# A change to a kernel

A Trainium2 kernel in Tile. Each change is traced through the code before it is run; then its result is given, and at the end why.

## The inputs

From the reference program:

~~~python
D_MODEL = 1024
BATCH = 1
SEQ = 512
DEPTH = 2
HEAD_DIM = 64
ROPE_DIM = HEAD_DIM // 4
ROPE_THETA = 500000.0
Q_BLOCK = 128
FOX_HEADS = D_MODEL // (2 * HEAD_DIM)
NSA_HEADS = D_MODEL // (2 * HEAD_DIM)
NSA_KV_GROUPS = 2
NSA_HPG = NSA_HEADS // NSA_KV_GROUPS
CMP_BLOCK = 32
CMP_STRIDE = 16
CMP_HIDDEN = 2 * HEAD_DIM
SLC_BLOCK = 64
SLC_TOPK = 16
WINDOW = 512
DIFF_HEADS = D_MODEL // (2 * HEAD_DIM)
MEM_TOKENS = 256
MEM_HEADS = 4
D_FF = 256 * math.ceil(8 * D_MODEL / 3 / 256)
N_EVEN = (DEPTH + 1) // 2
N_ODD = DEPTH // 2
RMS_EPS = 1e-6
FOX_W = FOX_HEADS * HEAD_DIM
NSA_W = NSA_HEADS * HEAD_DIM
NSA_KV_W = NSA_KV_GROUPS * HEAD_DIM
EVEN_SPLITS = (FOX_W, FOX_W, FOX_W, FOX_HEADS, NSA_W) + (NSA_KV_W,) * 6 + (3 * NSA_HEADS,)
EVEN_IN = sum(EVEN_SPLITS)
MIX_W = FOX_W + NSA_W
DIFF_QK_W = DIFF_HEADS * 2 * HEAD_DIM
DIFF_V_W = DIFF_HEADS * 2 * HEAD_DIM
ODD_IN = 2 * DIFF_QK_W + DIFF_V_W
MEM_W = MEM_HEADS * HEAD_DIM
~~~

The reference program's inputs, by name, type and shape:

~~~text
x: float32 [1, 512, 1024]
mem: float32 [1, 256, 1024]
positions: int32 [1, 512]
sandwich_g: float32 [2, 6, 1024]
mem_norm_g: float32 [2, 1024]
ev_w_in: float32 [1, 1024, 2848]
ev_fox_fbias: float32 [1, 8]
ev_cmp_pos_k: float32 [1, 32, 64]
ev_cmp_w1_k: float32 [1, 2048, 128]
ev_cmp_w2_k: float32 [1, 128, 64]
ev_cmp_pos_v: float32 [1, 32, 64]
ev_cmp_w1_v: float32 [1, 2048, 128]
ev_cmp_w2_v: float32 [1, 128, 64]
ev_w_out: float32 [1, 1024, 1024]
od_w_in: float32 [1, 1024, 3072]
od_lambda: float32 [1, 4, 64]
od_subln_g: float32 [1, 128]
od_w_out: float32 [1, 1024, 1024]
ca_wq: float32 [2, 1024, 256]
ca_wk: float32 [2, 1024, 256]
ca_wv: float32 [2, 1024, 256]
ca_wo: float32 [2, 256, 1024]
ffn_wg: float32 [2, 1024, 2816]
ffn_wu: float32 [2, 1024, 2816]
ffn_wd: float32 [2, 2816, 1024]
~~~

## The kernel

This version passes the check below. Parts that the changes do not touch are left out, as marked.

~~~python
import heapq
import math
from contextlib import ExitStack
import numpy as np
import concourse.bass as bass
import concourse.tile as tile
from concourse import mybir
from concourse.masks import make_identity
from concourse._compat import with_exitstack
F32 = mybir.dt.float32
F32R = mybir.dt.float32r
I32 = mybir.dt.int32
# ... lines 13 to 15 left out
PSUM = bass.MemoryType.PSUM
P = 128
T = 512
NT = T // P
D = 1024
KO = D // P
H = 8
DH = 64
# ... lines 24 to 26 left out
MEM = 256
NMB = MEM // P
NC_CMP = 31
# ... lines 30 to 45 stand in the diff
    backs = []
    for front, back in parts:
        front()
        backs.append(back)
        if len(backs) > n:
            backs.pop(0)()
        yield
    for b in backs:
        b()
    yield
def drain(g):
    for _ in g:
        pass
# ... lines 59 to 74 left out
        self.ops, self.seen, self.tags, self.caps, self.rows = [], {}, {}, {}, {}
# ... lines 76 to 78 left out
    def tile(self, pool, shape, dtype, tag, bufs):
        t = pool.tile(shape, dtype, tag=tag, name=tag, bufs=bufs)
        self.tags[t[:].tensor.name] = tag
        self.caps[tag] = bufs
        self.rows[t[:].tensor.name] = t[:].ap[0][0]
        return t
    def region(self, ap):
        dims = list(ap.ap)
        step, np_ = dims[0]
        row = self.rows.get(ap.tensor.name, step)
# ... lines 89 to 108 left out
            if ap.space == bass.MemoryType.DRAM and not str(ap.tensor.name).startswith("xsave"):
# ... lines 110 to 112 left out
                op["tiles"].add(name)
# ... lines 114 to 134 left out
        for _, k in list(ap.ap)[1:]:
# ... lines 136 to 170 left out
        ops = self.ops
# ... lines 172 to 179 left out
        for _ in range(self.ROUNDS):
# ... lines 181 to 188 left out
        self.span, self.at, self.fin, out = best[:4]
        return out
    def backward(self, run):
        span, at, fin, out, reuse = run
        ops, n = self.ops, len(self.ops)
# ... lines 194 to 201 left out
        ready = {e: [] for e in engines}
# ... lines 203 to 234 left out
        ops, eng, succ = self.ops, self.eng, self.succ
# ... lines 236 to 239 left out
            for t in o["tiles"]:
# ... lines 241 to 251 left out
            for t in o["tiles"]:
                start.setdefault(t, i)
                final[t] = i
        last = {}
        ready = {e: [] for e in ("tensor", "vector", "scalar", "gpsimd", "sync")}
# ... lines 257 to 260 left out
        at, ends = [0.0] * n, [0.0] * n
# ... lines 262 to 265 left out
            want = [t for t in ops[i]["tiles"] if t not in held]
# ... lines 267 to 318 left out
                    for t in ops[i]["tiles"]:
# ... lines 320 to 373 left out
class Trunk:
    def __init__(self, ctx, tc, a, out):
# ... lines 376 to 378 left out
        self.ps = ctx.enter_context(tc.tile_pool(name="ps", bufs=1, space=PSUM))
        self.pool_lo = False
        self.banks = {"mm": 2, "s": 3, "t": 2, "o": 1}
    def bank(self, tag):
        return self.nc.tile(self.ps, [P, 512], F32, "ps_" + tag, self.banks[tag])
    def tile(self, shape, dtype, tag, bufs=1):
        return self.nc.tile(self.sb, shape, dtype, tag, bufs)
    def mm(self, ps, L, R, first, last):
        (lh, ll), (rh, rl) = L, R
        mmul = self.nc.tensor.matmul
        mmul(ps, lh, rh, start=first, stop=False)
# ... lines 390 to 396 stand in the diff
        for dst, src in pieces:
            nc.sync.dma_start(dst(raw), src)
        if where is None:
            hi, lo = [self.tile([P, 1024], F32R, "w" + k, 4) for k in ("hi", "lo")]
        else:
            hi, lo = where()
        nc.scalar.activation(hi[:, :n], raw[:, :n], AF.Copy)
        (nc.gpsimd if self.pool_lo else nc.vector).tensor_sub(lo[:, :n], raw[:, :n], hi[:, :n].bitcast(F32))
        return hi, lo
    def w_cols(self, w, c0, nko, cols, ko0, where=None):
        src = w.rearrange("(ko p) c -> p ko c", p=P)[:, ko0:ko0 + nko, c0:c0 + cols]
        n = nko * cols
        hl = self.wunit([(lambda r: r[:, :n].rearrange("p (k c) -> p k c", c=cols), src)], n, where)
        return [t[:, :n].rearrange("p (k c) -> p k c", c=cols) for t in hl]
    def w_group(self, w, c0, cols, where=None):
        per = 1024 // cols
        units = [self.w_cols(w, c0, min(per, KO - k), cols, k, where) for k in range(0, KO, per)]
        return lambda ko: tuple(t[:, ko % per, :] for t in units[ko // per])
    def w_rows(self, w, c0, cols, k0, k1):
        per = 1024 // cols
        units = [self.w_cols(w, c0, min(per, k1 - k), cols, k) for k in range(k0, k1, per)]
        return lambda ko: tuple(t[:, (ko - k0) % per, :] for t in units[(ko - k0) // per])
    def split(self, hi, lo, src, scale=None):
        nc = self.nc
        if scale is None:
            nc.scalar.activation(hi, src, AF.Copy)
            nc.vector.tensor_sub(lo, src, hi.bitcast(F32))
        else:
            nc.scalar.activation(hi, src, AF.Copy, scale=scale)
            nc.vector.scalar_tensor_tensor(lo, src, scale, hi.bitcast(F32), op0=ALU.mult, op1=ALU.subtract)
    def gain(self, row):
        g = self.unit(F32)
        self.nc.sync.dma_start(g, row.to_broadcast([P, D]))
        return g
    def ptile(self, dtype=F32):
        return self.tile([P, 512], dtype, "p", 6)
    def qtile(self, dtype=F32):
        return self.tile([P, 512], dtype, "q", 4)
    def col(self, n=1, tag="c", bufs=16):
        return self.tile([P, n], F32, f"{tag}{n}", bufs)
# ... lines 437 to 443 left out
    def norm_T(self, src, g, dst, tb, ring="t"):
# ... lines 445 to 454 left out
    def hT_tiles(self):
        return [self.tile([P, KO, T], F32R, f"hT{k}") for k in ("hi", "lo")]
    def post_norm(self, ys, g, x, tb):
        nc = self.nc
        r = self.rstd(ys)
        for i in range(2):
            s = slice(i * 512, (i + 1) * 512)
            h = ys[i] if ys[i].space != PSUM else self.qtile()
            nc.vector.scalar_tensor_tensor(h, ys[i], r, g[:, s], op0=ALU.mult, op1=ALU.mult)
            (nc.vector if i else nc.gpsimd).tensor_add(x[tb][:, s], x[tb][:, s], h)
# ... lines 465 to 472 stand in the diff
        wf = self.w_group(w, c0, P)
        ps = self.bank("mm")
        for ko in range(KO):
            self.mm(ps, wf(ko), (hT[0][:, ko, :], hT[1][:, ko, :]), ko == 0, ko == KO - 1)
        return ps
    def proj_tok(self, wf, cols, hT, tb, tag="mm", ko=range(KO)):
        ps = self.bank(tag)
        s = slice(tb * P, (tb + 1) * P)
        for k in ko:
            self.mm(ps[:, :cols], (hT[0][:, k, s], hT[1][:, k, s]), wf(k), k == ko[0], k == ko[-1])
        return ps
    def rope(self, t, nh, tb, wid=DH):
# ... lines 485 to 494 left out
    def softmax_rows(self, sps, W, qb):
        nc = self.nc
        e, c = self.ptile(), self.col(4)
        mn, sm, r = [c[:, i:i + 1] for i in range(3)]
        nc.vector.tensor_tensor_reduce(e[:, :W], sps[:, :W], self.mask[:, 512 - W:512], op0=ALU.add, op1=ALU.min,
                                       scale=1.0, scalar=3.0e38, accum_out=mn)
# ... lines 501 to 528 stand in the diff
                                compare_op=ALU.is_ge, fill=BIG, base=0, channel_multiplier=1)
        pos_i = self.tile([P, NT], I32, "pos_i")
# ... lines 531 to 569 left out
        self.junk = self.tile([P, 512], F32, "junk")
# ... lines 571 to 574 left out
    def mem_kv(self, l, box):
# ... lines 576 to 578 left out
        units = []
        for k0 in range(0, KO, 2):
# ... lines 581 to 584 left out
        wf = lambda ko: tuple(t[:, ko % 2, :] for t in units[ko // 2])
        kT = self.unit().rearrange("p (i c m) -> p i c m", i=2, c=2)
        V = self.unit().rearrange("p (i b c) -> p i b c", i=2, b=2)
        box += [kT, V]
        for mb in range(NMB):
# ... lines 590 to 599 left out
            pt = self.bank("mm")
            for c in range(2):
                nc.tensor.transpose(pt[:, c * P:(c + 1) * P], t[:, c * P:(c + 1) * P], self.ident)
            s = slice(mb * P, (mb + 1) * P)
            self.split(kT[:, 0, :, s], kT[:, 1, :, s], pt[:, :MEM].rearrange("p (c m) -> p c m", m=P))
            yield
# ... lines 606 to 614 stand in the diff
        ch = [self.unit().rearrange("p (k c) -> p k c", c=P) for _ in range(2)]
        self.norm_T(self.xhalves(x, tb), c["g"][1], ch, 0)
        yield
        ps = self.proj_tok(c["wq"], MEM, ch, 0, "s")
        t = self.qtile()
        nc.scalar.activation(t[:, :MEM], ps[:, :MEM], AF.Copy, scale=-0.125)
        pt = self.bank("t")
# ... lines 622 to 627 left out
        for j in range(2):
# ... lines 629 to 636 left out
            for k in range(2):
                s = slice(k * MEM, (k + 1) * MEM)
                nc.scalar.activation(e[:, s], sps[:, s], AF.Exp, bias=mn[:, k:k + 1], scale=-1.0,
                                     accum_out=sm[:, k:k + 1])
            nc.vector.reciprocal(r, sm)
            for k in range(2):
                s = slice(k * MEM, (k + 1) * MEM)
# ... lines 644 to 657 stand in the diff
                s = slice(n * P, (n + 1) * P)
                hc = slice(h * DH, (h + 1) * DH)
                self.mm(ops[:DH, h * P:(h + 1) * P], (V[:, 0, mb, hc], V[:, 1, mb, hc]), (PT[0][:, s], PT[1][:, s]),
                        mb == 0, mb == NMB - 1)
        st = self.ptile()
# ... lines 663 to 676 left out
        yield
        if c["hT"] is None:
# ... lines 679 to 690 stand in the diff
            for tb in range(NT):
# ... lines 692 to 722 stand in the diff
        groups[-1].append(NCH - 1)
# ... lines 724 to 740 left out
        where = self.pt_tiles
# ... lines 742 to 773 left out
    def mixer0(self, x0):
        nc, a = self.nc, self.a
        w = a["ev_w_in"][0]
        wr = w.rearrange("(ko p) c -> p ko c", p=P)
# ... lines 778 to 784 stand in the diff
            v = lambda r, nk=nk: r[:, :nk * 288].rearrange("p (k c) -> p k c", c=288)
            hl = self.wunit([(lambda r, v=v: v(r)[:, :, 0:128], wr[:, k0:k0 + nk, 2440:2568]),
                             (lambda r, v=v: v(r)[:, :, 128:280], wr[:, k0:k0 + nk, 2696:2848]),
                             (lambda r, v=v: v(r)[:, :, 280:288], wr[:, k0:k0 + nk, 1536:1544])], nk * 288)
            units.append([v(t) for t in hl])
        wf = lambda ko: tuple(t[:, ko % 3, :] for t in units[ko // 3])
        self.norm_T(self.xhalves(x0, 0), g, hT, 0)
        for tb in range(NT):
            if tb < 3:
# ... lines 794 to 801 stand in the diff
            v = lambda r: r.rearrange("p (k c) -> p k c", c=512)
            hl = self.wunit([(lambda r, v=v: v(r)[:, :, 0:384], wr[:, k0:k0 + 2, 2056:2440]),
                             (lambda r, v=v: v(r)[:, :, 384:512], wr[:, k0:k0 + 2, 2568:2696])], 1024)
# ... lines 805 to 807 left out
        for tb in range(NT):
# ... lines 809 to 813 left out
            def back(t=t, tb=tb):
                pt = self.bank("mm")
# ... lines 816 to 825 stand in the diff
        gates = self.tile([P, NT, 24], F32, "gates")
# ... lines 827 to 841 stand in the diff
            q, k = slot(), slot()
            fox[p] = q, k
            self.split(q[:, 0:512], q[:, 512:1024], self.proj_T(w, p * P, hT), -0.125)
            yield
            self.split(k[:, 0:512], k[:, 512:1024], self.proj_T(w, 512 + p * P, hT))
            yield
        def fox_units(p):
# ... lines 849 to 856 stand in the diff
                        W = (qb + 1) * P
                        qs = slice(qb * P, W)
                        sps = self.bank("s")
                        self.mm(sps[:, :W], (q[b, qs], q[b, 512 + qb * P:512 + W]),
                                (k[b, 0:W], k[b, 512:512 + W]), True, False)
                        nc.tensor.matmul(sps[:, :W], augq[ar, h // 4, qs], augk[ar, h // 4, 0:W],
                                         start=False, stop=True)
# ... lines 864 to 919 stand in the diff
                nc.vector.tensor_tensor(e3, s3, cmask[:, qb, :][:, None, :].to_broadcast([P, 4, 32]), op=ALU.add)
                mn, sm, r = self.col(4), self.col(4), self.col(4)
                nc.vector.tensor_reduce(mn, e3, axis=AX.X, op=ALU.min)
                nc.vector.tensor_tensor(e3, mn[:, :, None].to_broadcast([P, 4, 32]), e3, op=ALU.subtract)
# ... lines 924 to 932 stand in the diff
                pt = self.bank("t")
# ... lines 934 to 995 stand in the diff
        nc.gpsimd.memset(m, 0.0)
        for qb in range(NT):
            nc.gpsimd.affine_select(out=m[:, qb, :], in_=m[:, qb, :], pattern=[[-16, 32]], compare_op=ALU.is_ge,
                                    fill=BIG, base=qb * P - 31, channel_multiplier=1)
# ... lines 1000 to 1004 left out
    def forget(self, lg):
# ... lines 1006 to 1037 left out
        for tb in range(NT):
# ... lines 1039 to 1047 left out
                nc.sync.dma_start(aug[0][i::32, f, :].bitcast(F32), cn[4 * f:4 * f + 4, i, :].bitcast(F32))
                nc.sync.dma_start(aug[1][2 + i::32, f, :].bitcast(F32), cc[4 * f:4 * f + 4, i, :].bitcast(F32))
# ... lines 1050 to 1058 stand in the diff
            pt = self.bank("t")
            nc.tensor.transpose(pt[:, 0:16], pos[0:16, :], self.ident[0:16, 0:16])
            Y = [t[:, :544].rearrange("p (r c) -> p r c", c=68) for t in self.pt_tiles()]
# ... lines 1062 to 1092 left out
                nc.sync.dma_start(w2[:, c, :], a[f"ev_cmp_w2_{kind}"][0])
            ps = self.bank("o")
# ... lines 1095 to 1110 stand in the diff
        slot = self.unit
        nlam, subg = self.lam()
        g = None
        box = {}
# ... lines 1115 to 1121 stand in the diff
            self.split(v[0][:, tb, :], v[1][:, tb, :], ps[:, :256])
        def proj_qk(hp, wf, tb, i):
            t2 = box[hp][1 + i]
            ps = self.proj_tok(wf, 256, hT, tb)
            t = self.qtile()
            nc.scalar.activation(t[:, :256], ps[:, :256], AF.Copy, scale=(-0.125, 1.0)[i])
            self.rope(t[:, :256], 4, tb)
            def back():
# ... lines 1130 to 1137 stand in the diff
        wv = lambda hp: self.w_group(w, 2048 + hp * 256, 256)
        wqk = lambda hp, i: self.w_group(w, i * 1024 + hp * 256, 256)
        def proj(hp):
            load(hp)
            wf = wv(hp)
            for tb in range(NT):
                proj_v(hp, wf, tb)
                yield
            for i in range(2):
                wf = wqk(hp, i)
                for tb in range(NT):
                    proj_qk(hp, wf, tb, i)
                    yield
            late.pop()()
        late = []
        first = None
        for tb in blocks:
# ... lines 1155 to 1165 left out
        proj_qk(0, first[1], NT - 1, 0)
        wf = wqk(0, 1)
        for tb in range(NT):
# ... lines 1169 to 1237 stand in the diff
        subg = self.tile([P, 1], F32, "subg")
        nc.sync.dma_start(subg, a["od_subln_g"].rearrange("o p -> p o"))
        nc.vector.tensor_scalar(subg, subg, 1.0 - LAM_INIT, None, op0=ALU.mult)
# ... lines 1241 to 1244 left out
        pv = pr[:, 0:128].rearrange("p (a d) -> p a d", d=DH)
        nc.vector.tensor_mul(pv, lv[:, :, 0, :], lv[:, :, 1, :])
        nc.vector.tensor_reduce(s, pv, axis=AX.X, op=ALU.add)
# ... lines 1248 to 1250 left out
        return nlam, subg
    def run(self):
        nc, a, tc = self.nc, self.a, self.tc
# ... lines 1254 to 1264 stand in the diff
    def load_x(self, src):
        x = [self.xtile() for _ in range(NT)]
        for tb in range(NT):
            self.nc.sync.dma_start(x[tb], src[tb * P:(tb + 1) * P, :])
        return x
# ... lines 1270 to 1276 left out
def kernel(**inputs):
# ... lines 1278 to 1284 left out
    for name in _INS:
        a = _np.ascontiguousarray(inputs[name])
        arrays[f"in_{name}_dram"] = a
        args.append(nc.dram_tensor(f"in_{name}_dram", a.shape, _mybir.dt.from_np(a.dtype), kind="ExternalInput").ap())
    for i, (shape, dtype) in enumerate(_OUTS):
        dt = _mybir.dt.from_np(_np.dtype(dtype))
        args.append(nc.dram_tensor(f"out_{i}_dram", shape, dt, kind="ExternalOutput").ap())
# ... lines 1292 to 1296 left out
~~~

## The check

Each version is built for the chip and then run in the instruction-level simulator with its race detector on. The run must end, and the outputs must be finite and agree with the reference within bounds. A version can fail by a data race, a semaphore race, a deadlock, NaN or inf, wrong values, a read of memory that it has not written, or a refusal by the build. The simulator fills memory that was never written with NaN and refuses most reads of bytes that still belong to an earlier tile. Tile gives a tile its slot at its first write; tiles of one tag take their slots in the order in which the code first writes them, while other ready work may be reordered; a deadlock over slots is found when the kernel is built.

## Change 1, to the kernel above

~~~diff
--- before.py
+++ after.py
@@ -30,16 +30,20 @@
 BIG = 1.0e30
 EPS = 1e-6
 LAM_INIT = 0.8 - 0.6 * math.exp(-0.3 * 1)
-PTS = 384
 SKEW = 3
-KA = 4
+CHAIN_O = "o"
+KA = 6
+ROWS = slice(0, DH), slice(DH, P)
+FILL0, FILL1, STAGE, LATE = 0.0, 1.0, 1.0, 32
 def weave(*streams):
-    live = [[g, 0, n] for g, n in streams]
+    merge(*[(g, [(i + 0.5) / n for i in range(n)]) for g, n in streams])
+def merge(*streams):
+    live = [[g, list(at)] for g, at in streams]
     while live:
-        k = min(range(len(live)), key=lambda i: (live[i][1] + 0.5) / live[i][2])
+        k = min(range(len(live)), key=lambda i: live[i][1][0] if live[i][1] else math.inf)
         try:
             next(live[k][0])
-            live[k][1] += 1
+            del live[k][1][:1]
         except StopIteration:
             live.pop(k)
 def skew(parts, n):
@@ -390,7 +394,7 @@
         mmul(ps, lh, rl, start=False, stop=False)
         mmul(ps, ll, rh, start=False, stop=last)
     def unit(self, dtype=F32R):
-        return self.tile([P, 1024], dtype, "u", 14)
+        return self.tile([P, 1024], dtype, "u", 16)
     def wunit(self, pieces, n, where=None):
         nc = self.nc
         raw = self.tile([P, 1024], F32, "raw", 3)
@@ -465,8 +469,7 @@
     def xtile(self):
         return self.tile([P, D], F32, "x", 4)
     def oS_tiles(self):
-        pairs = [self.xtile() for _ in range(KO // 2)]
-        return [pairs[k // 2][:, k % 2 * T:(k % 2 + 1) * T] for k in range(KO)]
+        return [self.xtile().rearrange("p (b c) -> p b c", b=NT) for _ in range(KO // 2)]
     def xhalves(self, x, tb):
         return [x[tb][:, 0:512], x[tb][:, 512:1024]]
     def proj_T(self, w, c0, hT):
@@ -501,28 +504,38 @@
         nc.scalar.activation(e[:, :W], e[:, :W], AF.Exp, bias=mn, scale=-1.0, accum_out=sm)
         nc.vector.reciprocal(r, sm)
         return e, r
+    def pt_tile(self):
+        return self.tile([P, 1024], F32R, "pt", 4)
     def pt_tiles(self):
-        return [self.tile([P, 3 * PTS + 512], F32R, "pt", 4) for _ in range(2)]
-    def put_PT(self, e, qb, PT):
-        nk = qb + 1
+        return [self.pt_tile(), self.pt_tile()]
+    def put_PT(self, e, qb):
+        n = (qb + 1) * P
         pt = self.bank("t")
-        for kb in range(nk):
+        for kb in range(qb + 1):
             self.nc.tensor.transpose(pt[:, kb * P:(kb + 1) * P], e[:, kb * P:(kb + 1) * P], self.ident)
-        src = pt[:, :nk * P].rearrange("p (a b) -> p a b", b=P)
-        dst = [t.rearrange("p (a b) -> p a b", b=P)[:, qb:qb + 3 * qb + 1:3, :] for t in PT]
-        self.split(dst[0], dst[1], src)
-    def PV(self, ops, PT, V, first, last):
-        for kb in range(4):
-            s = slice(kb * PTS + kb * P, kb * PTS + 512)
-            self.mm(ops[:, kb * P:512], V(kb), (PT[0][:, s], PT[1][:, s]), first and kb == 0, last and kb == 3)
+        t = self.pt_tile()
+        self.split(t[:, 0:n], t[:, 512:512 + n], pt[:, 0:n])
+        return lambda kb: (t[:, kb * P:(kb + 1) * P], t[:, 512 + kb * P:512 + (kb + 1) * P])
+    def PV(self, o, PV, first, last):
+        for i, ((hi, lo), v) in enumerate(PV):
+            both = v.rearrange("p e d -> p (e d)")
+            end = last and i == len(PV) - 1
+            self.nc.tensor.matmul(o, hi, both, start=first and i == 0, stop=False)
+            if end:
+                self.nc.tensor.matmul(o, lo, both, start=False, stop=True)
+            else:
+                self.nc.tensor.matmul(o[:, :DH], lo, v[:, 0, :], start=False, stop=False)
+    def add_parts(self, ops, dst):
+        v = ops.rearrange("p (n e d) -> p n e d", e=2, d=DH)
+        t = self.qtile()[:, 0:256].rearrange("p (n d) -> p n d", d=DH)
+        self.nc.scalar.activation(t, v[:, :, 1, :], AF.Copy)
+        self.nc.vector.tensor_tensor(dst, v[:, :, 0, :], t, op=ALU.add)
     def consts(self):
         nc, a = self.nc, self.a
         self.ident = self.tile([P, P], F32, "ident")
         make_identity(nc, self.ident)
         self.mhalf = self.tile([P, 4], F32, "mhalf")
         nc.gpsimd.memset(self.mhalf, -0.5)
-        self.ones = self.tile([P, P], F32, "ones")
-        nc.gpsimd.memset(self.ones, 1.0)
         self.mask = self.tile([P, 512], F32, "mask")
         nc.gpsimd.memset(self.mask, 0.0)
         nc.gpsimd.affine_select(out=self.mask[:, 384:512], in_=self.mask[:, 384:512], pattern=[[-1, P]],
@@ -606,9 +619,18 @@
     def chain(self, tb, c):
         nc, x = self.nc, c["x"]
         kT, V = c["mkv"]
+        nk = KO - KA
+        pt = self.bank("o")
+        for k in range(KA, KO):
+            nc.tensor.transpose(pt[:, (k - KA) * P:(k - KA + 1) * P], c["oS"][k // 2][:, tb, k % 2 * P:(k % 2 + 1) * P],
+                                self.ident)
+        oT = self.qtile(F32R).rearrange("p (i k q) -> p i k q", i=2, k=nk)
+        self.split(oT[:, 0], oT[:, 1], pt[:, :nk * P].rearrange("p (k q) -> p k q", k=nk), c["scale"])
         ys = [c["y"][tb][:, i * 512:(i + 1) * 512] for i in range(2)]
         for i in range(2):
-            ps = self.proj_tok(c["w"][i], 512, c["oT"], tb, ko=range(KA, KO))
+            ps = self.bank("mm")
+            for k in range(nk):
+                self.mm(ps, (oT[:, 0, k], oT[:, 1, k]), tuple(t[:, k, :] for t in c["w"][i]), k == 0, k == nk - 1)
             nc.vector.tensor_add(ys[i], ps, ys[i])
         self.post_norm(ys, c["g"][0], x, tb)
         yield
@@ -644,14 +666,14 @@
                 nc.gpsimd.tensor_scalar(e[:, s], e[:, s], r[:, k:k + 1], 1.0, op0=ALU.mult, op1=ALU.mult)
             es.append(e)
         yield
-        PT = [self.unit() for _ in range(2)]
+        PT = self.pt_tiles()
         for k in range(2):
             pt = self.bank("t")
             for i in range(4):
                 nc.tensor.transpose(pt[:, i * P:(i + 1) * P], es[k][:, i * P:(i + 1) * P], self.ident)
             s = slice(k * 512, (k + 1) * 512)
             self.split(PT[0][:, s], PT[1][:, s], pt)
-        ops = self.bank("o")
+        ops = self.bank(CHAIN_O)
         for h in range(4):
             for mb in range(NMB):
                 n = (h % 2) * 4 + (h // 2) * 2 + mb
@@ -679,12 +701,15 @@
             c["hT"] = self.hT_tiles()
         self.norm_T(self.xhalves(x, tb), c["g"][3], c["hT"], tb)
         yield
-    def first_heads(self, w, oS, c):
+    def first_heads(self, w, c):
         nc = self.nc
-        oT = c["oT"] = self.hT_tiles()
+        oT = self.hT_tiles()
         for k in range(KA):
-            self.split(oT[0][:, k, :], oT[1][:, k, :], oS[k])
-        yield
+            pt = self.bank("mm")
+            for qb in range(NT):
+                nc.tensor.transpose(pt[:, qb * P:(qb + 1) * P], c["oS"][k // 2][:, qb, k % 2 * P:(k % 2 + 1) * P], self.ident)
+            self.split(oT[0][:, k, :], oT[1][:, k, :], pt, c["scale"])
+            yield
         c["y"] = [self.xtile(), self.xtile(), self.unit(F32), self.unit(F32)]
         for i in range(2):
             wf = self.w_rows(w, i * 512, 512, 0, KA)
@@ -692,31 +717,33 @@
                 ps = self.proj_tok(wf, 512, oT, tb, ko=range(KA))
                 nc.scalar.activation(c["y"][tb][:, i * 512:(i + 1) * 512], ps, AF.Copy)
                 yield
-    def after_mixer(self, l, w, oS, x_src, c):
-        nc, a = self.nc, self.a
-        c.update(hT=None)
-        oT = c["oT"]
-        for k in range(KA, KO):
-            self.split(oT[0][:, k, :], oT[1][:, k, :], oS[k])
-        x = c["x"] = self.load_x(x_src)
-        g = c["g"] = [self.gain(a["sandwich_g"][l, i:i + 1, :]) for i in (1, 2)]
-        self.pool_lo = False
-        where = self.pt_tiles
-        c["w"] = [self.w_rows(w, i * 512, 512, KA, KO) for i in range(2)]
-        c["wq"] = self.w_group(a["ca_wq"][l], 0, MEM, where)
-        chains = []
-        for step in range(11):
-            for ch in chains:
-                next(ch, None)
-            if step < NT:
-                chains.append(self.chain(step, c))
-                next(chains[-1])
-            if step == 1:
-                g += [self.gain(a["sandwich_g"][l, i:i + 1, :]) for i in (3, 4)]
-            if step == 3:
-                c["wo"] = [self.w_cols(a["ca_wo"][l], 0, 1, 1024, k) for k in range(2)]
-        self.pool_lo = False
-        return x, c["hT"]
+    def last_heads(self, l, w, units, n, c, x_src, fill):
+        a = self.a
+        lead = SKEW if n > 2 else 1
+        step = 8.0 / n
+        def before():
+            yield from fill
+            yield from self.first_heads(w, c)
+            g = c["g"] = [self.gain(a["sandwich_g"][l, i:i + 1, :]) for i in (1, 2)]
+            c["w"] = [self.w_cols(w, i * 512, KO - KA, 512, KA) for i in range(2)]
+            c["wq"] = self.w_group(a["ca_wq"][l], 0, MEM)
+        def block(tb):
+            if tb == 0:
+                c["x"] = []
+            x = self.xtile()
+            self.nc.sync.dma_start(x, x_src[tb * P:(tb + 1) * P, :])
+            c["x"].append(x)
+            yield from self.chain(tb, c)
+        def rest():
+            c["wo"] = [self.w_cols(a["ca_wo"][l], 0, 1, 1024, k) for k in range(2)]
+            c["g"] += [self.gain(a["sandwich_g"][l, i:i + 1, :]) for i in (3, 4)]
+            yield
+        ready = [step * min(n * (tb + 1) - 1 + lead, 4 * n) + 0.25 for tb in range(NT)]
+        merge((skew(units, lead), [step * i for i in range(4 * n + 1)]),
+              (before(), [FILL0 + FILL1 * i for i in range(21)]),
+              (rest(), [ready[3] + 0.1]),
+              *[(block(tb), [max(ready[tb], LATE + tb) + STAGE * s if s < 5 else max(ready[tb] + STAGE * s, LATE + tb + STAGE * s, ready[3] + 0.2 if s > 4 else 0) for s in range(9)]) for tb in range(NT)])
+        return c["x"], c["hT"]
     def ffn(self, l, x, hT):
         nc, a = self.nc, self.a
         groups = [list(range(c, min(c + 3, NCH))) for c in range(0, NCH - 1, 3)]
@@ -778,7 +805,7 @@
         slot = self.unit
         hT = self.hT_tiles()
         g = self.gain(a["sandwich_g"][0, 0:1, :])
-        Vsw = [slot().rearrange("p (b c) -> p b c", c=256) for _ in range(2)]
+        Vsw = [slot().rearrange("p (b s e d) -> p b s e d", b=2, s=4, e=2) for _ in range(2)]
         lg = self.tile([P, NT, 32], F32, "lg")
         units = []
         for k0, nk in ((0, 3), (3, 3), (6, 2)):
@@ -794,8 +821,10 @@
                 self.norm_T(self.xhalves(x0, tb + 1), g, hT, tb + 1)
             ps = self.proj_tok(wf, 288, hT, tb)
             nc.scalar.activation(lg[:, tb, :], ps[:, 256:288], AF.Copy)
-            self.split(Vsw[0][:, tb, :], Vsw[1][:, tb, :], ps[:, 0:256])
-        kT = [slot(), slot()]
+            v = Vsw[tb // 2][:, tb % 2]
+            self.split(v[:, :, 0, :], v[:, :, 1, :], ps[:, 0:256].rearrange("p (s d) -> p s d", d=DH))
+        kT = [slot().rearrange("p (r t) -> p r t", r=2) for _ in range(2)]
+        kL = slot().rearrange("p (r t) -> p r t", r=2)
         zst = [slot(), slot()]
         wu = []
         for k0 in range(0, KO, 2):
@@ -816,10 +845,17 @@
                 for j in range(4):
                     nc.tensor.transpose(pt[:, j * P:(j + 1) * P], t[:, j * P:(j + 1) * P], self.ident)
                 hi, lo = slice(tb * P, (tb + 1) * P), slice(512 + tb * P, 512 + (tb + 1) * P)
-                for j, dst in enumerate(zst + kT):
+                kp = pt[:, 256:512].rearrange("p (r t) -> p r t", r=2)
+                for j, dst in enumerate(zst):
                     nc.scalar.activation(dst[:, hi], pt[:, j * P:(j + 1) * P], AF.Copy)
-                for j, dst in enumerate(zst + kT):
+                for gq in range(2):
+                    for half in range(2):
+                        nc.scalar.activation(kT[gq][ROWS[half], :, hi], kp[ROWS[gq]], AF.Copy)
+                for j, dst in enumerate(zst):
                     nc.vector.tensor_sub(dst[:, lo], pt[:, j * P:(j + 1) * P], dst[:, hi].bitcast(F32))
+                for gq in range(2):
+                    b = ROWS[gq]
+                    nc.vector.tensor_sub(kL[b, :, hi], kp[b], kT[gq][b, :, hi].bitcast(F32))
             late.append(back)
             if tb:
                 late.pop(0)()
@@ -827,15 +863,14 @@
         nc.scalar.activation(gates, lg[:, :, 0:24], AF.Tanh, scale=0.5)
         nc.vector.tensor_scalar(gates, gates, 0.5, 0.5, op0=ALU.mult, op1=ALU.add)
         augq, augk = self.forget(lg)
-        Vf = [[slot(), slot()] for _ in range(2)]
-        Vfv = [[t.rearrange("p (b c) -> p b c", c=512) for t in v] for v in Vf]
+        Vf = [slot().rearrange("p (h e d) -> p h e d", h=H, e=2) for _ in range(NT)]
         wf = self.w_group(w, 1024, 512)
         for tb in range(NT):
             ps = self.proj_tok(wf, 512, hT, tb)
             if late:
                 late.pop()()
-            self.split(Vfv[0][tb // 2][:, tb % 2, :], Vfv[1][tb // 2][:, tb % 2, :], ps)
-        kcBD, vc4 = self.compress(zst)
+            self.split(Vf[tb][:, :, 0, :], Vf[tb][:, :, 1, :], ps.rearrange("p (h d) -> p h d", d=DH))
+        kcT, kcL, vcBD = self.compress(zst)
         oS = self.oS_tiles()
         fox, nq, pc = {}, {}, {}
         def fox_proj(p):
@@ -849,8 +884,8 @@
             q, k = fox.pop(p)
             for j in range(2):
                 h = 2 * p + j
-                b = slice(j * DH, (j + 1) * DH)
-                PT = []
+                b = ROWS[j]
+                acc = []
                 ar = slice(32 * (h % 4), 32 * (h % 4) + 4)
                 for qb in range(NT):
                     def front(qb=qb, h=h, b=b, ar=ar, st=(st := {})):
@@ -864,56 +899,49 @@
                         e, r = self.softmax_rows(sps, W, qb)
                         nc.gpsimd.tensor_scalar(e[:, :W], e[:, :W], r, 1.0, op0=ALU.mult, op1=ALU.mult)
                         st["e"] = e
-                    def back(qb=qb, h=h, b=b, st=st, PT=PT):
+                    def back(qb=qb, h=h, st=st, acc=acc):
+                        PT = self.put_PT(st["e"], qb)
                         if qb == 0:
-                            PT += self.pt_tiles()
-                        self.put_PT(st["e"], qb, PT)
+                            acc.append(self.bank("o"))
+                        self.PV(acc[0][:, qb * P:(qb + 1) * P], [(PT(kb), Vf[kb][:, h]) for kb in range(qb + 1)], True, True)
                         if qb == 3:
-                            ops = self.bank("o")
-                            V = lambda kb: tuple(Vfv[i][kb // 2][:, kb % 2, h * DH:(h + 1) * DH] for i in range(2))
-                            self.PV(ops[:DH], PT, V, True, True)
-                            nc.scalar.activation(oS[p][b], ops[:DH], AF.Copy)
+                            self.add_parts(acc[0], oS[h // 4][:, :, h % 4 * DH:(h % 4 + 1) * DH])
                     yield front, back
         def nsa_q(gr):
-            qT = nq[gr] = [slot(), slot()]
-            units = []
-            for k0 in range(0, KO, 4):
-                v = lambda r: r.rearrange("p (k c) -> p k c", c=256)
-                hl = self.wunit([(lambda r, v=v, i=i: v(r)[:, :, i * P:(i + 1) * P],
-                                  wr[:, k0:k0 + 4, 1544 + i * 256 + gr * P:1544 + i * 256 + (gr + 1) * P])
-                                 for i in range(2)], 1024)
-                units.append([v(t) for t in hl])
-            wf = lambda ko: tuple(t[:, ko % 4, :] for t in units[ko // 4])
+            qT = nq[gr] = [slot().rearrange("p (i t) -> p i t", i=2) for _ in range(2)]
+            wf = self.w_group(w, 1544 + gr * 256, 256)
             for tb in range(NT):
                 ps = self.proj_tok(wf, 256, hT, tb)
                 t = self.qtile()
-                nc.scalar.activation(t[:, :256].rearrange("p (m g d) -> p g m d", g=2, d=DH),
-                                     ps[:, :256].rearrange("p (g m d) -> p g m d", g=2, d=DH), AF.Copy, scale=-0.125)
+                nc.scalar.activation(t[:, :256], ps[:, :256], AF.Copy, scale=-0.125)
                 self.rope(t[:, :256], 4, tb)
                 def back(t=t, tb=tb):
                     pt = self.bank("mm")
                     for j in range(2):
                         nc.tensor.transpose(pt[:, j * P:(j + 1) * P], t[:, j * P:(j + 1) * P], self.ident)
-                    hi, lo = slice(tb * P, (tb + 1) * P), slice(512 + tb * P, 512 + (tb + 1) * P)
-                    for j in range(2):
-                        nc.scalar.activation(qT[j][:, hi], pt[:, j * P:(j + 1) * P], AF.Copy)
-                    for j in range(2):
-                        nc.vector.tensor_sub(qT[j][:, lo], pt[:, j * P:(j + 1) * P], qT[j][:, hi].bitcast(F32))
+                    s = slice(tb * P, (tb + 1) * P)
+                    pv = pt[:, :256].rearrange("p (i q) -> p i q", i=2)
+                    for m in range(2):
+                        nc.scalar.activation(qT[m][ROWS[gr], :, s], pv[ROWS[m]], AF.Copy)
+                    for m in range(2):
+                        nc.vector.tensor_sub(qT[m][ROWS[1 - gr], :, s], pv[ROWS[m]], qT[m][ROWS[gr], :, s].bitcast(F32))
                 if late:
                     late.pop()()
                 late.append(back)
                 if tb == NT - 1:
                     late.pop()()
                 yield
+        def scores(ps, q, gr, hi, lo):
+            nc.tensor.matmul(ps, q, hi, start=True, stop=False)
+            nc.tensor.matmul(ps, q[ROWS[gr]], lo[ROWS[gr]], start=False, stop=True)
         def nsa_cmp(gr):
             qT, pcT = nq[gr], slot()
             pc[gr] = pcT
             for qb in range(NT):
                 qs, ql = slice(qb * P, (qb + 1) * P), slice(512 + qb * P, 512 + (qb + 1) * P)
                 sps = self.bank("s")
-                for j in range(2):
-                    self.mm(sps[:, j * 64:(j + 1) * 64], (qT[j][:, qs], qT[j][:, ql]),
-                            (kcBD[:, 0, :], kcBD[:, 1, :]), True, True)
+                for j in range(4):
+                    scores(sps[:, j * 32:(j + 1) * 32], qT[j % 2][:, j // 2, qs], gr, kcT[:, gr, :], kcL)
                 e = self.ptile()
                 ev, e3 = e[:, 0:P], e[:, 0:P].rearrange("p (h c) -> p h c", c=32)
                 s3 = sps[:, 0:P].rearrange("p (h c) -> p h c", c=32)
@@ -924,9 +952,8 @@
                 nc.scalar.activation(ev, ev, AF.Exp)
                 nc.vector.tensor_reduce(sm, e3, axis=AX.X, op=ALU.add)
                 nc.vector.reciprocal(r, sm)
-                gv = gates[:, qb, :].rearrange("p (g m b) -> p m g b", g=2, b=3)[:, 2 * gr:2 * gr + 2, :, 0]
-                rv = r.rearrange("p (m g) -> p m g", g=2)
-                nc.vector.tensor_mul(rv, rv, gv)
+                gv = gates[:, qb, :].rearrange("p (h b) -> p h b", b=3)[:, 4 * gr:4 * gr + 4, 0]
+                nc.vector.tensor_mul(r, r, gv)
                 if qb == 0:
                     nc.vector.tensor_scalar(r, r, self.rvalid, None, op0=ALU.mult)
                 nc.vector.tensor_tensor(e3, e3, r[:, :, None].to_broadcast([P, 4, 32]), op=ALU.mult)
@@ -934,62 +961,48 @@
                 nc.tensor.transpose(pt[:, 0:P], ev, self.ident)
                 self.split(pcT[:, qs], pcT[:, ql], pt[:, 0:P])
                 yield
-        def nsa_units(gr, m):
-            qT = nq[gr]
-            for gq in range(2):
-                h = 4 * gq + 2 * gr + m
-                b = slice(gq * DH, (gq + 1) * DH)
-                acc = []
-                for br in range(2):
-                    PT = []
-                    for qb in range(NT):
-                        def front(qb=qb, h=h, b=b, br=br, st=(st := {})):
-                            W = (qb + 1) * P
-                            sps = self.bank("s")
-                            self.mm(sps[:, :W], (qT[m][b, qb * P:W], qT[m][b, 512 + qb * P:512 + W]),
-                                    (kT[br][b, 0:W], kT[br][b, 512:512 + W]), True, True)
-                            e, r = self.softmax_rows(sps, W, qb)
-                            nc.gpsimd.tensor_scalar(e[:, :W], e[:, :W], r,
-                                                    gates[:, qb, 3 * h + 1 + br:3 * h + 2 + br],
-                                                    op0=ALU.mult, op1=ALU.mult)
-                            st["e"] = e
-                        def back(qb=qb, h=h, b=b, br=br, gq=gq, st=st, PT=PT, acc=acc):
-                            if qb == 0:
-                                PT += self.pt_tiles()
-                            self.put_PT(st["e"], qb, PT)
-                            if qb < 3:
-                                return
-                            if br == 0:
-                                acc.append(self.bank("o"))
-                            ops = acc[0]
-                            vs = slice(br * P + gq * DH, br * P + (gq + 1) * DH)
-                            V = lambda kb: (Vsw[0][:, kb, vs], Vsw[1][:, kb, vs])
-                            self.PV(ops[:DH], PT, V, br == 0, False)
-                            if br == 0:
-                                return
-                            cr = slice(32 * (2 * m + gq), 32 * (2 * m + gq) + 32)
-                            pcT = pc[gr]
-                            self.mm(ops[:DH], (vc4[cr, 0, b], vc4[cr, 1, b]), (pcT[cr, 0:512], pcT[cr, 512:1024]),
-                                    False, True)
-                            nc.scalar.activation(oS[4 + h // 2][(h % 2) * DH:(h % 2 + 1) * DH], ops[:DH], AF.Copy)
-                        yield front, back
+        def nsa_units(gr):
+            qT, pcT = nq[gr], pc[gr]
+            acc = []
+            for n in range(8 * NT):
+                qb, j, br = n // 8, n // 2 % 4, n % 2
+                def front(qb=qb, j=j, br=br, st=(st := {})):
+                    W = (qb + 1) * P
+                    h = 4 * gr + j
+                    sps = self.bank("s")
+                    scores(sps[:, :W], qT[j % 2][:, j // 2, qb * P:W], gr, kT[gr][:, br, 0:W], kL[:, br, 0:W])
+                    e, r = self.softmax_rows(sps, W, qb)
+                    nc.gpsimd.tensor_scalar(e[:, :W], e[:, :W], r, gates[:, qb, 3 * h + 1 + br:3 * h + 2 + br],
+                                            op0=ALU.mult, op1=ALU.mult)
+                    st["e"] = e
+                def back(qb=qb, j=j, br=br, st=st):
+                    PT = self.put_PT(st["e"], qb)
+                    if j == 0 and br == 0:
+                        o = self.bank("o")
+                        acc.append(o)
+                        hi, lo = [pcT[:, k + qb * P:k + (qb + 1) * P] for k in (0, 512)]
+                        nc.tensor.matmul(o, hi, vcBD[:, gr].rearrange("p j e d -> p (j e d)"), start=True, stop=False)
+                        nc.tensor.matmul(o.rearrange("p (j e d) -> p j e d", e=2, d=DH)[:, :, 0, :], lo,
+                                         vcBD[:, gr, :, 0, :], start=False, stop=False)
+                    pairs = [(PT(kb), Vsw[kb // 2][:, kb % 2, 2 * br + gr]) for kb in range(qb + 1)]
+                    self.PV(acc[-1][:, j * P:(j + 1) * P], pairs, False, br == 1 and j == 3)
+                    if j == 3 and br:
+                        self.add_parts(acc[-1], oS[2 + gr][:, qb, :].rearrange("p (j d) -> p j d", d=DH))
+                yield front, back
         cmask = self.cmask()
         drain(fox_proj(0))
         mkv = []
         for p in range(3):
             weave((skew(fox_units(p), SKEW), 9), (fox_proj(p + 1), 2))
         weave((skew(fox_units(3), SKEW), 9), (nsa_q(0), 4))
-        weave((skew(nsa_units(0, 0), SKEW), 17), (nsa_cmp(0), 17), (nsa_q(1), 8))
-        weave((skew(nsa_units(0, 1), SKEW), 17), (nsa_cmp(1), 17))
-        def tail():
-            yield from nsa_units(1, 0)
-            yield from nsa_units(1, 1)
-        c = dict(mkv=mkv)
-        def fill():
+        drain(nsa_cmp(0))
+        def queries():
+            yield from nsa_q(1)
+            yield from nsa_cmp(1)
             yield from self.mem_kv(0, mkv)
-            yield from self.first_heads(a["ev_w_out"][0], oS, c)
-        weave((skew(tail(), SKEW), 33), (fill(), 15))
-        return oS, c
+        weave((skew(nsa_units(0), SKEW), 33), (queries(), 14))
+        c = dict(mkv=mkv, hT=None, oS=oS, scale=None)
+        return self.last_heads(0, a["ev_w_out"][0], nsa_units(1), 8, c, a["x"][0], iter(()))
     def cmask(self):
         nc = self.nc
         m = self.tile([P, NT, 32], F32, "cmask")
@@ -1050,9 +1063,10 @@
         return aug
     def compress(self, z2):
         nc, a = self.nc, self.a
-        kcBD = self.tile([P, 2, 64], F32R, "kcBD")
-        vc4 = self.tile([P, 2, P], F32R, "vc4")
-        nc.gpsimd.memset(kcBD.bitcast(F32), 0.0)
+        kcT = self.tile([P, 2, 32], F32R, "kcT")
+        kcL = self.tile([P, 32], F32R, "kcL")
+        vcBD = self.tile([P, 2, 4, 2, DH], F32R, "vcBD")
+        nc.gpsimd.memset(vcBD.bitcast(F32), 0.0)
         for i, kind in enumerate("kv"):
             pos = self.qtile()[:, 0:P]
             nc.sync.dma_start(pos[0:16, :], a[f"ev_cmp_pos_{kind}"][0].rearrange("(m o) d -> m (o d)", o=2))
@@ -1095,16 +1109,19 @@
             if kind == "k":
                 nc.tensor.matmul(ps[:, 0:66], w2.rearrange("p a b -> p (a b)"), gl, start=True, stop=True)
                 for gq, c0 in ((0, 0), (1, 34)):
-                    b = slice(gq * DH, (gq + 1) * DH)
-                    self.split(kcBD[b, 0, gq * 32:(gq + 1) * 32], kcBD[b, 1, gq * 32:(gq + 1) * 32], ps[b, c0:c0 + 32])
+                    b = ROWS[gq]
+                    nc.scalar.activation(kcT[:, gq, :], ps[:, c0:c0 + 32], AF.Copy)
+                    nc.vector.tensor_sub(kcL[b], ps[b, c0:c0 + 32], kcT[b, gq, :].bitcast(F32))
             else:
                 g4 = self.qtile()[:, 0:256].rearrange("p (a b c) -> p a b c", a=2, b=4)
                 for gq, c0 in ((0, 0), (1, 34)):
                     nc.vector.tensor_copy(g4[:, gq], gl[:, None, c0:c0 + 32].to_broadcast([P, 4, 32]))
                     nc.tensor.matmul(ps[:, gq * DH:(gq + 1) * DH], g4[:, gq].rearrange("p a b -> p (a b)"), w2[:, 0, :],
                                      start=True, stop=True)
-                self.split(vc4[:, 0, :], vc4[:, 1, :], ps[:, 0:P])
-        return kcBD, vc4
+                for j in range(4):
+                    b = slice(32 * j, 32 * j + 32)
+                    self.split(vcBD[b, :, j, 0, :], vcBD[b, :, j, 1, :], ps[b, 0:P].rearrange("p (g d) -> p g d", d=DH))
+        return kcT, kcL, vcBD
     def mixer1(self, x, blocks):
         nc, a = self.nc, self.a
         w = a["od_w_in"][0]
@@ -1115,7 +1132,7 @@
         def load(hp):
             box[hp] = [slot().rearrange("p (b c) -> p b c", c=256) for _ in range(2)], \
                 [slot().rearrange("p (h q) -> p h q", q=512) for _ in range(2)], \
-                [slot().rearrange("p (h q) -> p h q", q=512) for _ in range(2)]
+                [slot().rearrange("p (h q) -> p h q", q=512) for _ in range(3)]
         def proj_v(hp, wf, tb):
             v = box[hp][0]
             ps = self.proj_tok(wf, 256, hT, tb)
@@ -1130,8 +1147,14 @@
                 pt = self.bank("mm")
                 for j in range(2):
                     nc.tensor.transpose(pt[:, j * P:(j + 1) * P], t[:, j * P:(j + 1) * P], self.ident)
-                s = (slice(None), slice(None), slice(tb * P, (tb + 1) * P))
-                self.split(t2[0][s], t2[1][s], pt[:, :256].rearrange("p (h q) -> p h q", q=P))
+                s = slice(tb * P, (tb + 1) * P)
+                pv = pt[:, :256].rearrange("p (h q) -> p h q", q=P)
+                for m in range(2):
+                    for r in (m, 1 - m) if i else (m,):
+                        nc.scalar.activation(t2[m][ROWS[r], :, s], pv[ROWS[m]], AF.Copy)
+                for m in range(2):
+                    lo = t2[2][ROWS[m], :, s] if i else t2[m][ROWS[1 - m], :, s]
+                    nc.vector.tensor_sub(lo, pv[ROWS[m]], t2[m][ROWS[m], :, s].bitcast(F32))
             while late:
                 late.pop()()
             late.append(back)
@@ -1169,69 +1192,54 @@
             proj_qk(0, wf, tb, 1)
         late.pop()()
         oS = self.oS_tiles()
-        def subln(h, ops):
-            sq, ot, dg = self.qtile(), self.qtile(), self.qtile()
-            nc.scalar.activation(sq, ops, AF.Square, scale=1.0 / math.sqrt(128.0))
-            nc.scalar.activation(ot, ops, AF.Copy, scale=subg)
-            yield
-            mps = self.bank("t")
-            for qb in range(NT):
-                nc.tensor.matmul(mps[:, 2 * qb:2 * qb + 2], sq[:, qb * P:(qb + 1) * P], self.ones[:, 0:2],
-                                 start=True, stop=True)
-            r, r2 = self.col(4), self.col(4)
-            nc.vector.tensor_scalar(r, mps[:, 0:8:2], EPS, None, op0=ALU.add)
-            nc.gpsimd.tensor_tensor(r2, r, self.mhalf, op=ALU.pow)
-            for qb in range(NT):
-                nc.gpsimd.tensor_scalar(dg[:, qb * P:(qb + 1) * P], self.ident, r2[:, qb:qb + 1], 1.0,
-                                        op0=ALU.mult, op1=ALU.mult)
-            yield
-            rps = self.bank("t")
-            nc.tensor.matmul(rps, self.ones, dg, start=True, stop=True)
-            nc.vector.tensor_mul(oS[h], ot, rps)
-        tails = []
-        def units(hp):
+        def subln(ops, dst):
+            n = len(dst)
+            ms, r, t = self.col(4), self.col(4), self.qtile()
+            for i in range(n):
+                nc.scalar.activation(self.junk[:, 0:P], ops[:, i * P:(i + 1) * P], AF.Square, scale=1.0 / math.sqrt(128.0),
+                                     accum_out=ms[:, i:i + 1])
+            nc.vector.tensor_copy(t[:, :n * P], ops[:, :n * P])
+            nc.vector.tensor_scalar(ms[:, :n], ms[:, :n], EPS, None, op0=ALU.add)
+            nc.gpsimd.tensor_tensor(r[:, :n], ms[:, :n], self.mhalf[:, :n], op=ALU.pow)
+            for i, d in enumerate(dst):
+                nc.gpsimd.tensor_scalar(d, t[:, i * P:(i + 1) * P], r[:, i:i + 1], 1.0, op0=ALU.mult, op1=ALU.mult)
+        def units(hp, order, width, dst):
             v, q, k = box.pop(hp)
-            for j in range(2):
-                h = 2 * hp + j
-                PT = []
-                for qb in range(NT):
-                    def front(qb=qb, j=j, st=(st := {})):
-                        W = (qb + 1) * P
-                        er = []
-                        for half in range(2):
-                            b = slice(half * DH, (half + 1) * DH)
-                            sps = self.bank("s")
-                            self.mm(sps[:, :W], (q[0][b, j, qb * P:W], q[1][b, j, qb * P:W]),
-                                    (k[0][b, j, 0:W], k[1][b, j, 0:W]), True, True)
-                            er.append(self.softmax_rows(sps, W, qb))
-                        (e1, r1), (e2, r2) = er
-                        nc.gpsimd.tensor_scalar(e2[:, :W], e2[:, :W], r2, nlam, op0=ALU.mult, op1=ALU.mult)
-                        nc.vector.scalar_tensor_tensor(e1[:, :W], e1[:, :W], r1, e2[:, :W], op0=ALU.mult, op1=ALU.add)
-                        st["e"] = e1
-                    def back(qb=qb, j=j, h=h, st=st, PT=PT):
-                        if qb == 0:
-                            PT += self.pt_tiles()
-                        self.put_PT(st["e"], qb, PT)
-                        for t in tails:
-                            next(t, None)
-                        if qb == 3:
-                            ops = self.bank("o")
-                            V = lambda kb: (v[0][:, kb, j * P:(j + 1) * P], v[1][:, kb, j * P:(j + 1) * P])
-                            self.PV(ops, PT, V, True, True)
-                            tails.append(subln(h, ops))
-                            next(tails[-1])
-                    yield front, back
+            acc = []
+            for n, (j, qb) in enumerate(order):
+                def front(qb=qb, j=j, st=(st := {})):
+                    W = (qb + 1) * P
+                    er = []
+                    for m in range(2):
+                        sps = self.bank("s")
+                        qm = q[m][:, j, qb * P:W]
+                        nc.tensor.matmul(sps[:, :W], qm, k[m][:, j, 0:W], start=True, stop=False)
+                        nc.tensor.matmul(sps[:, :W], qm[ROWS[m]], k[2][ROWS[m], j, 0:W], start=False, stop=True)
+                        er.append(self.softmax_rows(sps, W, qb))
+                    (e1, r1), (e2, r2) = er
+                    nc.gpsimd.tensor_scalar(e2[:, :W], e2[:, :W], r2, nlam, op0=ALU.mult, op1=ALU.mult)
+                    nc.vector.scalar_tensor_tensor(e1[:, :W], e1[:, :W], r1, e2[:, :W], op0=ALU.mult, op1=ALU.add)
+                    st["e"] = e1
+                def back(qb=qb, j=j, n=n, st=st):
+                    PT = self.put_PT(st["e"], qb)
+                    i = n % width
+                    if i == 0:
+                        acc.append(self.bank("o"))
+                    for kb in range(qb + 1):
+                        self.mm(acc[-1][:, i * P:(i + 1) * P], PT(kb), [t[:, kb, j * P:(j + 1) * P] for t in v],
+                                kb == 0, kb == qb)
+                    if i == width - 1:
+                        subln(acc[-1], dst(n // width))
+                yield front, back
         mkv = []
+        heads = [(j, qb) for j in range(2) for qb in range(NT)]
         for hp in range(3):
-            weave((skew(units(hp), 1), 9), (proj(hp + 1), 12))
-        c = dict(mkv=mkv)
-        def fill():
-            yield from self.mem_kv(1, mkv)
-            yield from self.first_heads(a["od_w_out"][0], oS, c)
-        weave((skew(units(3), 1), 9), (fill(), 15))
-        for t in tails:
-            drain(t)
-        return oS, c
+            by_head = units(hp, heads, 4, lambda n, hp=hp: [oS[hp][:, qb, n * P:(n + 1) * P] for qb in range(NT)])
+            weave((skew(by_head, 1), 9), (proj(hp + 1), 12))
+        c = dict(mkv=mkv, hT=None, oS=oS, scale=subg)
+        by_block = units(3, [(j, qb) for qb in range(NT) for j in range(2)], 2,
+                         lambda n: [oS[3][:, n, j * P:(j + 1) * P] for j in range(2)])
+        return self.last_heads(1, a["od_w_out"][0], by_block, 2, c, self.xsave, self.mem_kv(1, mkv))
     def lam(self):
         nc, a = self.nc, self.a
         nlam = self.tile([P, 1], F32, "nlam")
@@ -1254,11 +1262,9 @@
         x = self.load_x(a["x"][0])
         self.consts()
         self.xsave = tc.nc.dram_tensor("xsave", (T, D), F32, kind="Internal").ap()
-        oS, c = self.mixer0(x)
-        x, hT = self.after_mixer(0, a["ev_w_out"][0], oS, a["x"][0], c)
+        x, hT = self.mixer0(x)
         blocks = self.ffn(0, x, hT)
-        oS, c = self.mixer1(x, blocks)
-        x, hT = self.after_mixer(1, a["od_w_out"][0], oS, self.xsave, c)
+        x, hT = self.mixer1(x, blocks)
         for tb in self.ffn(1, x, hT):
             nc.sync.dma_start(self.out[0, tb * P:(tb + 1) * P, :], x[tb])
         nc.issue(tc)
~~~

### Trace

1. Hunks in order.
- Constants: `PTS` goes, `KA` 4→6, `ROWS` halves and timing constants are added; `merge` orders generators by a list of times.
- Tag "u" 14→16 slots of 4 KiB.
- `oS_tiles`: four "x" tiles, token-major `[P,4,256]`.
- "pt" tile 1664→1024 columns; `put_PT` takes one tile per block; `PV` has P^T stationary; `add_parts` is new.
- `ones` removed.
- `chain`: transposes of `oS` into bank "o", `oT` in a "q" tile, PT from "pt".
- `first_heads`: transposes in "mm"; `after_mixer` becomes `last_heads`.
- `mixer0`: Vsw, kT/kL, Vf and qT re-laid; `scores` uses two matmuls; new `nsa_units`.
- `compress`: kcT, kcL, vcBD.
- `mixer1`: stacked q/k, new `subln`, `units`; `run` adjusted.

2. Space per partition. "u" +8192 B, "pt" 4×(6656−4096) = −10240 B, `ones` −512 B, vcBD 4096 B against vc4 1024 B, kcT+kcL 384 B against 512 B. Net +384 B. The total cannot be formed.

3. `scores` with stacked parts. `qT[m]` rows `ROWS[gr]` hold hi and rows `ROWS[1-gr]` hold lo of head 2i+m; `qT[j % 2][:, j // 2]` is therefore head 4gr+j. `kT[gq]` holds hi in both halves, so the K=128 matmul gives qh·kh + ql·kh. The second, `q[ROWS[gr]]` with `lo[ROWS[gr]]`, adds qh·kl, both operands starting on the same partition. `kL[b]` is written for both gq and all four tb. In the `tensor_sub` into `qT[m][ROWS[1-gr]]` one input is PSUM and one SBUF, so the two-SBUF-quadrant rule is not touched. For kcT, the w2 copy loop over `c` is partly left out; the printed `ps[:, 0:66]` has 128 output rows. `mixer1` follows the same scheme with `t2[2]` as k lo.

4. Do the PSUM groups survive? Fox: `acc[0]` block qb uses `start=True` on columns qb·128; the previous block's group is complete by then. The Trainium skill, "PSUM — Partial Sum Buffer", states that the first-matmul flag clears bits and not data, so `add_parts` at qb 3 reads all 512 columns intact. NSA: one `start=True` over 512 columns, then everything accumulates; the stop falls at j=3, br=1, last kb. `nsa_cmp` writes four sequential 32-column groups. vcBD is zeroed by `memset` before its diagonal blocks are split in.

5. Is the end of `PV` right? `both` is (v_hi, v_lo). The final matmul `lo × both` adds lo·v_hi and a small lo·v_lo; `add_parts` sums the halves. Its vector op has one PSUM input.

6. `chain` shapes: nk=2, `qtile` 512 = 2·2·128. k=6,7 read `oS[3][:, tb, 0:256]`; `w_cols(w, i*512, 2, 512, 6)` is 1024 columns. `first_heads` reads `oS[0..2]`, k=0..5, all written before `last_heads`. The scale `subg` is per feature, which after the transpose is the partition.

7. Merge times, layer 0 (n=8, step 1, lead 3). Unit step i runs at time i; back m runs at step m+3, and backs 29–31 at step 32. ready = 10.25, 18.25, 26.25, 32.25; block starts max(ready, 32+tb) = 32, 33, 34, 35. At the tie at 32 `min` takes the first stream, so all backs are traced before block 0. `before` has finished near time 14 (6+8 yields, then the tail). `rest` runs at 32.35, ahead of stage 5 at 37.

8. Layer 1 (n=2, step 4, lead 1). Step 8 at time 32 runs the last back; the blocks start at 32, 33, 34, 35. `mem_kv` plus `first_heads` took 15 steps with 9 from `first_heads`, so now about 6+14+1 = 21 fits the list ending at time 20. `c["mkv"]`, `c["w"]` and `c["g"]` exist before any block.

9. Bank "o" has one slot. Order: last `acc`, released by `add_parts` or `subln`; then chain `pt` for tb=0..3, each released by its `split`; `ops` comes at about stage 4. Each `ops` is read at `st = self.ptile()` in the same stage as far as printed. No holder waits on a later "o" tile in the printed lines.

10. Tag "x", four slots, at `last_heads`. `oS[0..2]` hold three, and `oS[3]` takes one at its first write, in the units of `last_heads`. `first_heads` frees `oS[0..2]`; `c["y"][0]`, `c["y"][1]` take two; one is free. `oS[3]` stays live until chain 3's transposes.
- x0 takes the free slot.
- chain 0's `post_norm` ends `y[0]`, and x1 takes it.
- chain 1 ends `y[1]`, and x2 takes it.
- x3 needs `oS[3]`'s slot. Its DMA is traced before chain 3's transposes, the last readers of `oS[3]`.

Do those transposes wait on x3? They need `oS[3]`, `ident` and bank "o" only; x3 is first read in `post_norm`. The DMA sits on the sync queue and the transposes on TensorE, so the wait closes no cycle unless a sync instruction behind it is needed first. `rest` is traced at 32.35, before time 35, and the `c["w"]` loads earlier still. Bank "o" before chain 3's `pt` was last held by chain 2's `pt` at time 34; chain 0's `ops` at 36 follows it.

11. Tags "whi"/"wlo", four slots each. `c["w"]` takes 2 and lives until chain 3 stage 0. `c["wq"]` has lost `where`; 256 columns give per=4, so 2 units, live until chain 3's q projection. That fills all four. `c["wo"]` needs 2 more, written at 32.35, and can have slots only after chain 3's `mm` ends `c["w"]`. In trace order the `activation` into `wo` hi stands on ScalarE ahead of the `split` of chains 1–3, which those `mm` need. Issued in that order it is a cycle. Other ready work may be reordered, and no later "whi" tile is written until `ffn`, so the scalar ops of chains 1–3 can pass it. The two `raw` tiles waiting occupy 2 of 3 slots, with no other user in the window. The kernel's own scheduler tracks `caps` and `held`; its deciding lines are left out.

12. Tag "u", sixteen slots, layer 0 peak. Vsw 2, kT 2, kL 1, Vf 4, zst 2, aug 2 and g 1 make 14 early; zst and g end at `compress`. During `nsa_units(0)`: 5 + qT 4 + pcT 2 + mkv 2 = 13, plus unprinted `mem_kv` temporaries; Vf is gone. In `last_heads`: 5 + qT 2 + pcT 1 + mkv 2 + y 2 + g 2 = 14, then the attention tiles end before g 2 and `ch` 2 per chain. Layer 1: two boxes of 7 = 14, plus nothing printed; at the end 7 + 2 + 2 + 2 = 13 plus temporaries. All stay within 16.

13. "hT" has one slot per tag. `first_heads` writes `oT` after the last projection readers (`nsa_q(1)`, `proj(3)`), and `oT` ends before chain's `c["hT"]`. "pt": one tile per back, and pairs per chain, each consumed within its stage. No printed line still uses `self.ones`.

14. Weighing. Values, layouts and PSUM flags close. The risks are slot pressure: `c["wo"]` in a full "w" ring (step 11) and x3 against `oS[3]` (step 10). Both resolve because the freeing work depends on neither waiting write: `self.mm(ps, (oT...), c["w"][i]...)` needs only `oS[3]` and `c["w"]`. A deadlock at build is the likeliest failure, a space refusal next. The forecast is a pass.

Verdict before the run: it passes the check (chance of passing: 62 in 100).

### Result

The version passed the check.

## Why change 1 passed

A near version failed with a data race:

~~~text
PsumBankConflict: PSUM bank conflict (core 0): PE WRITE(ps_o_758) and the earlier PE WRITE(ps_o_758) both use PSUM bank 7, partitions 0-31, and nothing orders them: the earlier instruction is PE instruction #1751 and engine PE is only synchronized with PE instructions through #1731. PSUM collision: two Tensor Engine matmuls from different row tiles (stationary operands at SBUF partitions 0 and 32, tiling mode 32x128) write the same PSUM bank quadrant (partitions 0-127 and 0-127) without ordering. The PE array runs different row tiles of one tiling mode concurrently; on trn2 this is NRT error 1004 (PSUM_COLLISION) at 4 or more fp32 columns per matmul and silently wrong sums at 1-2 columns.
[cut]
~~~

From that version to this one (the hunks that bear on the fault; one other is left out):

~~~diff
--- before.py
+++ after.py
@@ -962,31 +962,32 @@
                 self.split(pcT[:, qs], pcT[:, ql], pt[:, 0:P])
                 yield
-        def nsa_units(gr, order, dst):
+        def nsa_units(gr):
             qT, pcT = nq[gr], pc[gr]
             acc = []
-            for n, (j, qb) in enumerate(order):
-                for br in range(2):
-                    def front(qb=qb, j=j, br=br, st=(st := {})):
-                        W = (qb + 1) * P
-                        h = 4 * gr + j
-                        sps = self.bank("s")
-                        scores(sps[:, :W], qT[j % 2][:, j // 2, qb * P:W], gr, kT[gr][:, br, 0:W], kL[:, br, 0:W])
-                        e, r = self.softmax_rows(sps, W, qb)
-                        nc.gpsimd.tensor_scalar(e[:, :W], e[:, :W], r, gates[:, qb, 3 * h + 1 + br:3 * h + 2 + br],
-                                                op0=ALU.mult, op1=ALU.mult)
-                        st["e"] = e
-                    def back(qb=qb, j=j, br=br, st=st, n=n):
-                        PT = self.put_PT(st["e"], qb)
-                        if n % 4 == 0 and br == 0:
-                            acc.append(self.bank("o"))
-                        o = acc[-1][:, n % 4 * P:(n % 4 + 1) * P]
-                        pairs = [(PT(kb), Vsw[kb // 2][:, kb % 2, 2 * br + gr]) for kb in range(qb + 1)]
-                        if br:
-                            cr = slice(32 * j, 32 * j + 32)
-                            pairs.append(([pcT[cr, k + qb * P:k + (qb + 1) * P] for k in (0, 512)], vc4[cr, gr]))
-                        self.PV(o, pairs, br == 0, br == 1)
-                        if n % 4 == 3 and br:
-                            self.add_parts(acc[-1], dst(n // 4))
-                    yield front, back
+            for n in range(8 * NT):
+                qb, j, br = n // 8, n // 2 % 4, n % 2
+                def front(qb=qb, j=j, br=br, st=(st := {})):
+                    W = (qb + 1) * P
+                    h = 4 * gr + j
+                    sps = self.bank("s")
+                    scores(sps[:, :W], qT[j % 2][:, j // 2, qb * P:W], gr, kT[gr][:, br, 0:W], kL[:, br, 0:W])
+                    e, r = self.softmax_rows(sps, W, qb)
+                    nc.gpsimd.tensor_scalar(e[:, :W], e[:, :W], r, gates[:, qb, 3 * h + 1 + br:3 * h + 2 + br],
+                                            op0=ALU.mult, op1=ALU.mult)
+                    st["e"] = e
+                def back(qb=qb, j=j, br=br, st=st):
+                    PT = self.put_PT(st["e"], qb)
+                    if j == 0 and br == 0:
+                        o = self.bank("o")
+                        acc.append(o)
+                        hi, lo = [pcT[:, k + qb * P:k + (qb + 1) * P] for k in (0, 512)]
+                        nc.tensor.matmul(o, hi, vcBD[:, gr].rearrange("p j e d -> p (j e d)"), start=True, stop=False)
+                        nc.tensor.matmul(o.rearrange("p (j e d) -> p j e d", e=2, d=DH)[:, :, 0, :], lo,
+                                         vcBD[:, gr, :, 0, :], start=False, stop=False)
+                    pairs = [(PT(kb), Vsw[kb // 2][:, kb % 2, 2 * br + gr]) for kb in range(qb + 1)]
+                    self.PV(acc[-1][:, j * P:(j + 1) * P], pairs, False, br == 1 and j == 3)
+                    if j == 3 and br:
+                        self.add_parts(acc[-1], oS[2 + gr][:, qb, :].rearrange("p (j d) -> p j d", d=DH))
+                yield front, back
         cmask = self.cmask()
         drain(fox_proj(0))
@@ -996,15 +997,11 @@
         weave((skew(fox_units(3), SKEW), 9), (nsa_q(0), 4))
         drain(nsa_cmp(0))
-        heads = [(j, qb) for j in range(4) for qb in range(NT)]
-        blocks = [(j, qb) for qb in range(NT) for j in range(4)]
         def queries():
             yield from nsa_q(1)
             yield from nsa_cmp(1)
             yield from self.mem_kv(0, mkv)
-        by_head = nsa_units(0, heads, lambda n: oS[2][:, :, n * DH:(n + 1) * DH])
-        weave((skew(by_head, SKEW), 33), (queries(), 14))
+        weave((skew(nsa_units(0), SKEW), 33), (queries(), 14))
         c = dict(mkv=mkv, hT=None, oS=oS, scale=None)
-        by_block = nsa_units(1, blocks, lambda n: oS[3][:, n, :].rearrange("p (j d) -> p j d", d=DH))
-        return self.last_heads(0, a["ev_w_out"][0], by_block, 8, c, a["x"][0], iter(()))
+        return self.last_heads(0, a["ev_w_out"][0], nsa_units(1), 8, c, a["x"][0], iter(()))
     def cmask(self):
         nc = self.nc
@@ -1069,5 +1066,6 @@
         kcT = self.tile([P, 2, 32], F32R, "kcT")
         kcL = self.tile([P, 32], F32R, "kcL")
-        vc4 = self.tile([P, 2, 2, DH], F32R, "vc4")
+        vcBD = self.tile([P, 2, 4, 2, DH], F32R, "vcBD")
+        nc.gpsimd.memset(vcBD.bitcast(F32), 0.0)
         for i, kind in enumerate("kv"):
             pos = self.qtile()[:, 0:P]
@@ -1121,6 +1119,8 @@
                     nc.tensor.matmul(ps[:, gq * DH:(gq + 1) * DH], g4[:, gq].rearrange("p a b -> p (a b)"), w2[:, 0, :],
                                      start=True, stop=True)
-                self.split(vc4[:, :, 0, :], vc4[:, :, 1, :], ps[:, 0:P].rearrange("p (g d) -> p g d", d=DH))
-        return kcT, kcL, vc4
+                for j in range(4):
+                    b = slice(32 * j, 32 * j + 32)
+                    self.split(vcBD[b, :, j, 0, :], vcBD[b, :, j, 1, :], ps[b, 0:P].rearrange("p (g d) -> p g d", d=DH))
+        return kcT, kcL, vcBD
     def mixer1(self, x, blocks):
         nc, a = self.nc, self.a
~~~

The weakest place was the single "o" bank in `nsa_units`, which four heads share through `acc[-1][:, j * P:(j + 1) * P]`. The rule is in the near version's message, and the Trainium skill, "PSUM — Partial Sum Buffer", agrees: two TensorE writes from different row tiles of one tiling mode into one bank and quadrant collide, and program order does not separate them.

The near version added the compressed branch per head with `cr = slice(32 * j, 32 * j + 32)` and `pcT[cr, ...]` stationary, a 32-row matmul. In the `blocks` order, j = 0 to 3 fall in one `acc` tile. The message names stationary partitions 0 and 32 in `ps_o_758`, which are the starts of `cr` for j = 0 and j = 1. The starting kernel also sliced by `cr`, but took one "o" tile per head, so each tile saw one such row tile.

This version uses `pcT[:, ...]` over all 128 partitions against `vcBD`. `nc.gpsimd.memset(vcBD.bitcast(F32), 0.0)` zeroes it, and `vcBD[b, :, j, ...]` fills only head j's 32 rows. One full-height matmul pair serves all four heads, and the zeros cancel the cross terms. The later `PV` matmuls are full height too. On the chip: not run.

The trace in hindsight. Steps 4, 10 and 11 carried the forecast, but no step tested row tiles. Step 4 checked the "o" bank for flags only and noted the `memset` without the collision that `vcBD` avoids.

False: step 12, "zst and g end at `compress`": the last printed read of `g` is `norm_T` in the first loop, so the early count is 13, not 14. Its count for `last_heads` is 13, not 14, because `kT[0]` is last read in `nsa_units(0)`. Step 14, "needs only `oS[3]` and `c["w"]`": banks "o" and "mm", a "q" tile and the `split` are needed too.

Steps 9 and 10 guessed the stage of `ops`; steps 3, 8 and 11 rested on left-out lines. The pass settles the slot doubts over `c["wo"]` and x3, and the space doubt.

To carry over. When a change puts several heads or blocks into one PSUM tile, list the start partition and height of every matmul's stationary operand into that tile. Two different row tiles of one tiling mode must not write one PSUM bank and quadrant unordered: use separate banks, a wait or an explicit drain between them, or one full-height matmul against a zero-padded operand.
